# A change to a kernel

A Trainium2 kernel in Tile. Each change is traced through the code before it is run; then its result is given, and at the end why.

## The inputs

From the reference program:

~~~python
D_MODEL = 1024
BATCH = 1
SEQ = 256
DEPTH = 2
N_MIXERS = 2
EPS = 1e-6
LRU_WIDTH = 1280
LRU_BLOCKS = 10
LRU_BLOCK_W = LRU_WIDTH // LRU_BLOCKS
LRU_CONV = 4
LRU_C = 8.0
N_HEADS = 16
HEAD_DIM = 64
N_KV = 4
GROUP = N_HEADS // N_KV
N_BRANCH = 3
CMP_BLOCK = 32
CMP_STRIDE = 16
CMP_HIDDEN = 256
SEL_BLOCK = 64
N_SELECT = 8
WINDOW = 512
Q_BLOCK = 64
FORCED_BONUS = 1e4
NEG = -1e30
Q_COLS = N_HEADS * HEAD_DIM
KV_COLS = 2 * N_KV * HEAD_DIM
NSA_IN = Q_COLS + N_BRANCH * KV_COLS + N_BRANCH * N_HEADS
D_FF = 3072
FFN_CONV = 3
GRID_W = 64
CTX_LEN = 256
CONV_W = 512
CONV_K = 31
NA_HEADS = 8
NA_W = NA_HEADS * HEAD_DIM
NA_KH_MAX = 8
NA_KW = 16
NA_QCW = 16
NA_KCW = 32
NA_NCB = GRID_W // NA_QCW
GQA_Q_HEADS = 8
GQA_KV_HEADS = 2
GQA_Q_W = GQA_Q_HEADS * HEAD_DIM
GQA_KV_W = GQA_KV_HEADS * HEAD_DIM
Q_BLOCK_2 = 128
FFN_HIDDEN = ((8 * D_MODEL + 767) // 768) * 256
ROPE_THETA = 10000.0
NEG_2 = -1e30
IN_WIDTH = sum(IN_SPLITS)
_drawn_inputs = setup_inputs
def setup_inputs(seed=0):
    out = dict(first_inputs(seed))
    for name, value in second_inputs(seed + 1).items():
        if name != "x":
            out[name + "_2"] = value
    return out
def setup_inputs(seed=0):
    import zlib
    import numpy as np
    out = dict(_drawn_inputs(seed))
    spreads = {}
    factors = {'lru_gate_b': 3.116,
     'nsa_cmp_b1': 8.0,
     'ffn_conv_b': 3.666,
     'b_mod_2': 4.288,
     'norm1_g_2': 6.2,
     'norm2_g_2': 2.696,
     'conv_b_2': 8.0,
     'conv_ln_g_2': 6.082,
     'conv_ln_b_2': 8.0,
     'na_rpb_2': 8.0,
     'q_norm_g_2': 8.0,
     'k_norm_g_2': 8.0}
    for name, (base, spread) in spreads.items():
        noise = np.random.default_rng([zlib.crc32(name.encode()), seed]).standard_normal(out[name].shape)
        drawn = base * np.exp(spread * noise) if base else spread * noise
        out[name] = __import__('jax').numpy.asarray(drawn.astype(out[name].dtype))
    for name, factor in factors.items():
        out[name] = (out[name] * factor).astype(out[name].dtype)
    return out
~~~

## The kernel

This version passes the check below. Parts that the changes do not touch are left out, as marked.

~~~python
import numpy as np
import concourse.bass as bass
import concourse.tile as tile
from concourse import mybir
F32 = mybir.dt.float32
F32R = mybir.dt.float32r
AF = mybir.ActivationFunctionType
ALU = mybir.AluOpType
PSUM = bass.MemoryType.PSUM
EPS = 1e-6
NEG = -1e30
T = 256
NH = 16
SLOPES = [2.0 ** (-8.0 * (i + 1) / NH) for i in range(NH)]
# ... lines 15 to 32 left out
def head_order():
    return [((2 * p + hf) * 4 + r) for p in range(2) for r in range(4) for hf in range(2)]
def constants():
# ... lines 36 to 50 left out
    qs = np.zeros((128, 8), np.float32)
    ho = head_order()
    for i in range(8):
        for hf in range(2):
# ... lines 55 to 65 left out
    tt = np.arange(256)
# ... lines 67 to 69 left out
        hf, w = dd // 32, dd % 32
# ... lines 71 to 94 left out
def pack(inp):
# ... lines 96 to 168 left out
    for l in range(2):
        w = g["w_in_2"][l]
        a, nq_, nk_, nv, gq_, gk_, gv, gt = 0, 1024, 1536, 2048, 2560, 3072, 3200, 3328
        tiles = tcols(gk_, 1)
# ... lines 173 to 185 left out
        br = np.stack([g["w_conv_out_2"][l], g["w_na_out_2"][l], g["w_gqa_out_2"][l][gro]])
# ... lines 187 to 192 left out
def build(tc, A, out, stop=99):
# ... lines 194 to 196 left out
    copy = nc.scalar.copy
    mm = nc.tensor.matmul
    tt = nc.vector.tensor_tensor
    stt = nc.vector.scalar_tensor_tensor
    ts = nc.vector.tensor_scalar
    AX = mybir.AxisListType.X
    def pool(name, bufs=1, side="left", **kw):
        return tc.tile_pool(name=name, bufs=bufs, side=side, reuse_waits="tile", **kw)
    with ExitStack() as es:
        cp = es.enter_context(pool("cp"))
        wp = es.enter_context(pool("wp"))
        sp = es.enter_context(pool("sp"))
# ... lines 209 to 217 left out
        def V(name, i, n=1):
            o = VEC[name][0] + i
            return vec[:, o:o + n]
# ... lines 221 to 228 left out
        def wtile(ap, w=1024):
            raw = wp.tile([128, 1024], F32, name="raw", tag="raw", bufs=3)
            nc.sync.dma_start(raw[:, :w], ap)
            h = wp.tile([128, 1024], F32R, name="wh", tag="wh", bufs=4)
            l = wp.tile([128, 1024], F32R, name="wl", tag="wl", bufs=4)
            copy(h[:, :w], raw[:, :w])
            tt(l[:, :w], raw[:, :w], h[:, :w].bitcast(F32), op=ALU.subtract)
            return h[:, :w], l[:, :w]
        def mview(ch, k):
            return [c.rearrange("p (k c) -> p k c", k=k) for c in ch]
        def mtile(ap):
            return mview(wtile(ap), 8)
        def mm3(ps, w, xx, start, stop):
# ... lines 242 to 247 stand in the diff
        def bc(ap, n):
            return ap.unsqueeze(1).to_broadcast([ap.shape[0], n, ap.shape[1]])
        def v2(ps):
            return ps.rearrange("p (a t) -> p a t", a=2)
        def rsqrt_small(pl, src, n, scale, nm):
            r = pl.tile([128, n], F32, name=nm, bufs=2)
            v = pl.tile([128, n], F32, name=nm + "v", bufs=2)
            t = pl.tile([128, n], F32, name=nm + "t", bufs=2)
            act(r, src, AF.Sqrt, scale=scale, bias=epst)
            ts(v, src, scale, EPS, op0=ALU.mult, op1=ALU.add)
            nc.vector.reciprocal(r, r)
            tt(t, r, r, op=ALU.mult)
            tt(t, t, v, op=ALU.mult)
            ts(t, t, -0.5, 1.5, op0=ALU.mult, op1=ALU.add)
            tt(r, r, t, op=ALU.mult)
            return r
        def col_sums(ps, o, src, first, last, ncols=T):
            for t in range(ncols // 128):
                mm(ps[:, o + 2 * t:o + 2 * t + 2], src[:, 128 * t:128 * t + 128], one2, start=first and t == 0,
                   stop=last, skip_group_check=True)
        def spread(ps, r, c0, ntok, first=True):
            for t in range(ntok):
                mm(ps[:, 128 * t:128 * t + 128], r[:, c0 + 2 * t:c0 + 2 * t + 1].to_broadcast([128, 128]), ident,
                   start=first and t == 0, stop=True, skip_group_check=True)
# ... lines 272 to 274 left out
        def mm_ps(nm="mm"):
            return pmm.tile([128, 512], F32, name=nm, tag="mm", bufs=3)
        def ac_ps(nm="ac"):
            return pmm.tile([128, 512], F32, name=nm, tag="ac", bufs=4)
        xgh = p1.tile([128, 8, T], F32R, name="xgh")
        xgl = p1.tile([128, 8, T], F32R, name="xgl")
        xs = (xgh, xgl)
        class Norm:
            def __init__(self, gname, gi):
                self.g, self.gi = gname, gi
                self.ps = mm_ps("nps")
            def pair(self, i):
                for k in (2 * i, 2 * i + 1):
                    g = V(self.g, self.gi + k)
                    act(xgh[:, k], x[:, k], AF.Identity, scale=g)
                    stt(xgl[:, k], x[:, k], g, xgh[:, k].bitcast(F32), op0=ALU.mult, op1=ALU.subtract)
                sq = sp.tile([128, 2, T], F32, name="sq", bufs=2)
# ... lines 292 to 302 left out
        def out_proj(acc, ws, ys, first, last, on_pair=None):
# ... lines 304 to 324 left out
        def modulation():
# ... lines 326 to 333 left out
            def steps(l):
                for g in range(3):
# ... lines 336 to 345 left out
                    pt = pmm.tile([128, 512], F32, name="gm", tag="gm", bufs=1)
# ... lines 347 to 355 left out
        with pool("lru") as lp:
# ... lines 357 to 399 left out
            def gate_w(i):
                n = 1024 if i < 2 else 512
                raw = wp.tile([128, 1024], F32, name="raw", tag="raw", bufs=3)
# ... lines 403 to 459 left out
            for j in range(5):
# ... lines 461 to 463 left out
                ws = [wtile(A["lru_out"][2 * j + kk]) for kk in range(2)]
# ... lines 465 to 474 left out
        def conv_ffn(l, nm, next_norm):
            with pool(f"ffn{l}") as fp:
# ... lines 477 to 483 left out
                for j in range(13):
                    cur = None
                    if j < 12:
                        pab = []
                        for h in range(2):
                            ps = mm_ps("pab")
                            for i in range(2):
                                proj(ps[:, i * T:i * T + T], mtile(A[f"ffn_in{l}"][4 * j + 2 * h + i]), xs, first=i == 0)
                            pab.append(ps)
                        ap = apads[j % 2]
                        tt(ap[:, :, 2:258], v2(pab[0]), bc(nm.rstd, 2), op=ALU.mult)
                        cv = fp.tile([128, 2, T], F32, name="cv", bufs=2)
                        for i in range(2):
                            f = 2 * j + i
                            act(cv[:, i], ap[:, i, 2:258], AF.Identity, scale=V("ffn_cw", 72 * l + 48 + f),
                                bias=V("ffn_cb", 24 * l + f))
                            for k in range(2):
                                stt(cv[:, i], ap[:, i, k:k + T], V("ffn_cw", 72 * l + 24 * k + f), cv[:, i],
                                    op0=ALU.mult, op1=ALU.add)
                        act(cv, cv, AF.Gelu_apprx_tanh)
                        tt(cv, cv, bc(nm.rstd, 2), op=ALU.mult)
                        tt(cv, v2(pab[1]), cv, op=ALU.mult)
                        fh = fp.tile([128, 2, T], F32R, name="fh", bufs=2)
                        fl = fp.tile([128, 2, T], F32R, name="fl", bufs=2)
                        copy(fh, cv)
                        tt(fl, cv, fh.bitcast(F32), op=ALU.subtract)
                        cur = (fh, fl)
                    if prev is not None:
                        ws = [wtile(A[f"ffn_out{l}"][2 * (j - 1) + kk]) for kk in range(2)]
                        if j == 12:
                            nxt = next_norm()
                        out_proj(acc, ws, [[a[:, kk] for a in prev] for kk in range(2)], j == 1, j == 12,
                                 nxt and nxt.pair)
                    prev = cur
                nxt.finish()
            return nxt
        nm = conv_ffn(0, nm, lambda: Norm("nsa_g", 0))
        if stop == 2:
            return finish()
        with pool("nsa") as np_, ExitStack() as ph:
            px = ph.enter_context(pool("nsx"))
            rtok = nm.tok
            hrtok = np_.tile([128, 4], F32, name="hrtok")
            ts(hrtok, rtok, 0.5, None, op0=ALU.mult)
            w2 = np_.tile([128, 256], F32, name="w2")
            b1t = np_.tile([1, 512], F32, name="b1t")
            on64 = np_.tile([1, 64], F32, name="on64")
# ... lines 531 to 540 stand in the diff
            nc.gpsimd.memset(blk, 0.0)
            hz = px.tile([128, 2, 2, 4, 32], F32, name="hz")
            nc.gpsimd.memset(hz, 0.0)
            def in_pair(t0):
                ps = mm_ps()
                for i in range(2):
                    proj(ps[:, i * T:i * T + T], mtile(A["nsa_in"][t0 + i]), xs, first=i == 0)
                return ps
            for kv in range(2):
                ps = in_pair(2 * kv)
                st = px.tile([128, 2, T], F32, name="st", bufs=2)
                tt(st, v2(ps), bc(nm.rstd, 2), op=ALU.mult)
                bk = px.tile([128, 2, 2, T], F32, name=f"bk{kv}")
                for hf in range(2):
                    src = st[hf * 64:hf * 64 + 64]
# ... lines 556 to 558 left out
                pos = V("cmp_pos", 16 * kv, 16)
                dst = blk[:, kv].rearrange("p j (g c) -> p j g c", g=4)
                for hf in range(2):
                    pp = pos[:, 8 * hf:8 * hf + 8].unsqueeze(2).unsqueeze(3).to_broadcast([128, 8, 4, 15])
                    tt(dst[:, 8 * hf:8 * hf + 8, :, 0:15], v[:, :, :, hf:hf + 15, 0], pp, op=ALU.add)
            ph_ps = ac_ps("ph")
            def compress_part(q):
                w1 = []
                for kv in range(2):
                    raw = px.tile([128, 1024], F32, name="w1r", bufs=3)
                    nc.sync.dma_start(raw, A["cmp_w1"][kv, q])
                    w1.append(raw.rearrange("p (j c) -> p j c", j=4))
                for j in range(4):
                    for kv in range(2):
                        mm(ph_ps[kv * 64:kv * 64 + 64, 0:T], blk[:, kv, 4 * q + j], w1[kv][:, j],
                           start=q == 0 and j == 0, stop=False, skip_group_check=True)
            def keys(br):
# ... lines 576 to 585 stand in the diff
                pv = [mm_ps(f"pv{q}") for q in range(2)]
                for k0, nk in ((0, 3), (3, 3), (6, 2)):
                    ch = mview(wtile(A["nsa_v"][br, :, 280 * k0:280 * (k0 + nk)], 280 * nk), nk)
                    for q in range(2):
                        n = slice(q * 128, q * 128 + 128)
                        for k in range(nk):
                            kk = k0 + k
                            mm(pv[q][:, :280], xgh[:, kk, n], ch[0][:, k], start=kk == 0, stop=False)
                            mm(pv[q][:, :280], xgh[:, kk, n], ch[1][:, k], start=False, stop=False)
                            mm(pv[q][:, :280], xgl[:, kk, n], ch[0][:, k], start=False, stop=kk == 7)
                for q in range(2):
                    act(vs[:, q, br], pv[q][:, 0:T], AF.Identity, scale=rtok[:, 2 * q:2 * q + 1])
                    act(gts[:, q, 24 * br:24 * br + 24], pv[q][:, T:280], AF.Tanh, scale=hrtok[:, 2 * q:2 * q + 1])
            qf = np_.tile([128, 8, T], F32, name="qf")
            qh = np_.tile([128, 8, T], F32R, name="qh")
            ql = np_.tile([128, 8, T], F32R, name="ql")
            def queries(j):
                ps = in_pair(8 + 2 * j)
                for i in range(2):
                    m = 2 * j + i
                    stt(qf[:, m], ps[:, i * T:i * T + T], C("qsc", m, m + 1), nm.rstd, op0=ALU.mult, op1=ALU.mult)
                s = slice(2 * j, 2 * j + 2)
                copy(qh[:, s], qf[:, s])
                tt(ql[:, s], qf[:, s], qh[:, s].bitcast(F32), op=ALU.subtract)
# ... lines 610 to 621 left out
            ts(gts, gts, 1.0, 0.5, op0=ALU.add, op1=ALU.mult)
            for kv in range(2):
                mm(ph_ps[kv * 64:kv * 64 + 64, 0:T], on64, b1t[:, kv * T:kv * T + T],
                   start=False, stop=True, skip_group_check=True)
            hid = px.tile([128, T], F32, name="hid")
            act(hid, ph_ps[:, 0:T], AF.Gelu_apprx_tanh)
            pt = ac_ps("pt")
# ... lines 629 to 642 left out
            for hf in range(2):
                r = slice(hf * 64, hf * 64 + 64)
                nc.vector.tensor_copy(kcz[r, :, hf * 16:hf * 16 + 16], pkv[r, :, hf])
            vc = np_.tile([128, 2, 64], F32, name="vc")
            pvc = ac_ps("pvc")
            for p in range(2):
                for i in range(2):
                    mm(pvc[:, p * 64:p * 64 + 64], hz[:, i, p].rearrange("p a b -> p (a b)"),
                       w2[:, 128 + i * 64:192 + i * 64], start=i == 0, stop=i == 1)
            copy(vc, pvc[:, 0:128].rearrange("p (a b) -> p a b", a=2))
# ... lines 653 to 657 left out
            def cmp_attention(p):
                hs = slice(8 * p, 8 * p + 8)
                for q in range(2):
                    psc = ac_ps("psc")
                    for i in range(4):
                        mm(psc[:, 32 * i:32 * i + 32], qf[:, 4 * p + i, q * 128:q * 128 + 128], kcz[:, p],
                           start=True, stop=True)
                    sc = pa_.tile([128, 8, 16], F32, name="sc", bufs=2)
                    tt(sc, psc[:, 0:128].rearrange("p (h c) -> p h c", h=8),
                       bc(C("cmpd", 16 * q, 16 * q + 16), 8), op=ALU.add)
                    tt(sc, sc, C("slp", 8 * p, 8 * p + 8).unsqueeze(2).to_broadcast([128, 8, 16]), op=ALU.mult)
                    mx = pa_.tile([128, 8], F32, name="cmx", bufs=2)
                    nc.vector.tensor_reduce(mx, sc, axis=AX, op=ALU.max)
                    tt(sc, sc, mx.unsqueeze(2).to_broadcast([128, 8, 16]), op=ALU.subtract)
                    act(sc, sc, AF.Exp)
                    nc.vector.tensor_reduce(mx, sc, axis=AX, op=ALU.add)
                    nc.vector.reciprocal(mx, mx)
                    tt(mx, mx, gts[:, q, hs], op=ALU.mult)
                    tt(sc, sc, bc(C("cmpm", 16 * q, 16 * q + 16), 8), op=ALU.mult)
                    tt(pcz[:, q, p, :, 0:16], sc, mx.unsqueeze(2).to_broadcast([128, 8, 16]), op=ALU.mult)
                    ptc = ac_ps("ptc")
                    for i in range(2):
                        nc.tensor.transpose(ptc[:, 128 * i:128 * i + 128],
                                            pcz[:, q, p, 4 * i:4 * i + 4].rearrange("p a b -> p (a b)"), ident)
                    copy(pct[:, 2 * p:2 * p + 2, q * 128:q * 128 + 128], ptc[:, 0:256].rearrange("p (a b) -> p a b", a=2))
            dist = C("dist")
# ... lines 684 to 711 stand in the diff
                        act(p0[:, hf, br], p0[:, hf, br], AF.Exp, bias=mx[:, hf, 0, br:br + 1],
                            accum_out=ls[:, hf, 0, br:br + 1])
                        act(p1_[:, hf, br], p1_[:, hf, br], AF.Exp, bias=mx[:, hf, 1, br:br + 1],
                            accum_out=ls[:, hf, 1, br:br + 1])
                nc.vector.reciprocal(ls, ls)
                gv = gts.rearrange("p q (b h) -> p q b h", b=3)[:, :, 1:3, 2 * i:2 * i + 2]
                tt(ls, ls, gv.rearrange("p q b h -> p h q b"), op=ALU.mult)
                tt(p0, p0, ls[:, :, 0].unsqueeze(3).to_broadcast([128, 2, 2, 128]), op=ALU.mult)
                for hf in range(2):
                    tt(p1_[:, hf], p1_[:, hf], ls[:, hf, 1].unsqueeze(2).to_broadcast([128, 2, T]), op=ALU.mult)
                pta = pa_.tile([128, 2, 2, T], F32, name="pta", bufs=2)
                ptb = pa_.tile([128, 2, 2, 128], F32, name="ptb", bufs=2)
                tb = ac_ps("tb")
                for hf in range(2):
                    ta = ac_ps("ta")
                    for br in range(2):
                        nc.tensor.transpose(ta[:, br * T:br * T + 128], p0[:, hf, br], ident)
                        nc.tensor.transpose(ta[:, br * T + 128:br * T + T], p1_[:, hf, br, 0:128], ident)
                        nc.tensor.transpose(tb[:, hf * 256 + br * 128:hf * 256 + br * 128 + 128],
                                            p1_[:, hf, br, 128:256], ident)
                    copy(pta[:, hf], v2(ta))
                copy(ptb, tb.rearrange("p (a b t) -> p a b t", a=2, b=2))
                po = ac_ps("po")
                for kt in range(2):
                    for br in range(2):
                        for hf in range(2):
                            c = slice((2 * p + hf) * 64, (2 * p + hf) * 64 + 64)
                            n = slice(128 * kt, T)
                            mm(po[hf * 64:hf * 64 + 64, n], vs[:, kt, br, c], (ptb if kt else pta)[:, hf, br],
                               start=kt == 0 and br == 0, stop=False, skip_group_check=True)
                for hf in range(2):
                    r0 = 32 * (2 * (i % 2) + hf)
                    mm(po[hf * 64:hf * 64 + 64, 0:T], vc[r0:r0 + 32, p], pct[r0:r0 + 32, i // 2],
                       start=False, stop=True, skip_group_check=True)
                copy(qh[:, i], po[:, 0:T])
                tt(ql[:, i], po[:, 0:T], qh[:, i].bitcast(F32), op=ALU.subtract)
# ... lines 748 to 752 left out
            for j in range(4):
                ws = [wtile(A["nsa_out"][2 * j + kk]) for kk in range(2)]
# ... lines 755 to 772 left out
                t = sp.tile([128, T], F32, name="nt", bufs=2)
# ... lines 774 to 776 left out
        class Stats:
# ... lines 778 to 780 left out
            def tile(self, k):
                sq = sp.tile([128, 2, T], F32, name="sq", bufs=2)[:, 0]
                act(sq, self.src[:, k], AF.Square)
                col_sums(self.ps, 0, sq, k == 0, k == 7)
# ... lines 785 to 788 left out
        class FinalNorm:
            def __init__(self):
                self.ps = mm_ps("fps")
            def pair(self, i):
                for k in (2 * i, 2 * i + 1):
                    g = V("fin_g", k)
                    sq = sp.tile([128, 2, T], F32, name="sq", bufs=2)
                    s1, s2 = sq[:, 0], sq[:, 1]
# ... lines 797 to 811 left out
        with pool("cx0", side="right") as c0:
            cx = c0.tile([128, 8, T], F32, name="cx0")
            nc.sync.dma_start(cx, A["ctxT"])
            st = Stats(cx, ac_ps)
            for k in range(8):
                st.tile(k)
# ... lines 818 to 821 left out
        def mm_ps(nm="mm"):
            turn[0] += 1
            if turn[0] % 4 == 0:
                return pmm.tile([128, 512], F32, name=nm, tag="gm", bufs=1)
            return pmm.tile([128, 512], F32, name=nm, tag="mm", bufs=3)
# ... lines 827 to 830 left out
        def out_group(aps, ys, l, gate, streams, N, last):
            stats = {}
            nk = len(ys)
# ... lines 834 to 846 left out
            ws = [mview(wtile(a), nk) for a in aps]
# ... lines 848 to 861 left out
        def modulation_rows(gd, l):
            sc = []
            for s in range(2):
                cb = gd.tile([128, 1024], F32, name=f"cb{s}")
# ... lines 866 to 882 left out
        def layer(l):
            nq = 2 if l == 0 else 1
            NQ = nq * T
# ... lines 886 to 889 left out
            v3 = lambda a: a.rearrange("p (s t) -> p s t", s=nq)
            e_tg, e_of, e_la, e_oh = ExitStack(), ExitStack(), ExitStack(), ExitStack()
            tgp = e_tg.enter_context(pool(f"tg{l}", side="right"))
            ofp = e_of.enter_context(pool(f"of{l}"))
            of = [ofp.tile([128, 4, NQ], F32, name=f"of{b}") for b in range(3)]
            la = e_la.enter_context(pool(f"la{l}"))
            y = of[0]
            cwh = la.tile([128, 124], F32, name="cwh")
            ts(cwh, V("cw", 124 * l, 124), 0.5, None, op0=ALU.mult)
            pk = ac_ps("gk")
# ... lines 900 to 902 left out
            pv = [mm_ps(f"pv{q}") for q in range(4)]
            def v_mm(pv, qs_, chs):
                for q in qs_:
                    n = slice(q * 128, q * 128 + 128)
                    for (k0, nk), c in zip(V_PIECES, chs):
                        for k in range(nk):
                            kk = k0 + k
                            mm(pv[q][:, :320], hh[:, kk, n], c[0][:, k], start=kk == 0, stop=False)
                            mm(pv[q][:, :320], hh[:, kk, n], c[1][:, k], start=False, stop=False)
                            mm(pv[q][:, :320], hl[:, kk, n], c[0][:, k], start=False, stop=kk == 7)
            proj(pk[:, T:512], ch, hs, n=slice(T, 512))
            v_mm(pv, (2, 3), vch)
            proj(pk[:, 0:T], ch, hs, n=slice(0, T), first=False)
            v_mm(pv, (0, 1), vch)
            for q in (2, 3, 0, 1):
                copy(vv[:, q, 0:320], pv[q][:, 0:320])
            with pool(f"gq{l}") as gp:
                raw = gp.tile([128, 5, 512], F32, name="raw5")
                pss = ac_ps("pss")
                first = [True]
                def head_sums(i, n, ps):
                    copy(raw[:, i, 0:n], ps[:, 0:n])
                    sq = gp.tile([128, 512], F32, name="hsq", bufs=1)
                    act(sq[:, 0:n], ps[:, 0:n], AF.Square)
                    for t in range(n // 128):
                        o = 8 * i + 2 * t
                        mm(pss[:, o:o + 2], sq[:, 128 * t:128 * t + 128], C("bones"), start=first[0], stop=True,
                           skip_group_check=True)
                        first[0] = False
                head_sums(0, 512, pk)
                for i in range(1, 5):
# ... lines 934 to 944 stand in the diff
                    rq = sp.tile([128, 40], F32, name="rq0")
                    r_ = rsqrt_small(sp, pss[:, 0:8], 8, 1.0 / 64, "rk")
                    nc.vector.tensor_copy(rq[:, 0:8], r_)
                    r_ = rsqrt_small(sp, pss[:, 8:40].rearrange("p (i t) -> p i t", i=4)[:, :, 0:4], 16, 1.0 / 64, "rq")
                    nc.vector.tensor_copy(rq[:, 8:40].rearrange("p (i t) -> p i t", i=4)[:, :, 0:4],
                                          r_.rearrange("p (i t) -> p i t", i=4))
                def head_norm(i):
                    n = 512 if i == 0 else NQ
                    rw = raw[:, i, 0:n]
                    pb = ac_ps("hn")
                    for t in range(n // 128):
                        o = 8 * i + 2 * t
                        for hf in range(2):
                            mm(pb[hf * 64:hf * 64 + 64, 128 * t:128 * t + 128],
                               rq[:, o + hf:o + hf + 1].to_broadcast([128, 64]), ident,
                               start=t == 0, stop=True, skip_group_check=True)
                    stt(rw, rw, V("kn", l) if i == 0 else qg8, pb[:, 0:n], op0=ALU.mult, op1=ALU.mult)
                    pr = ac_ps("pr")
                    mm(pr[:, 0:T], C("rotm"), raw[:, i, 0:T], start=True, stop=True)
                    t = gp.tile([128, 512], F32, name="hsq", bufs=1)
                    tt(t[:, 0:T], pr[:, 0:T], C("sin"), op=ALU.mult)
# ... lines 966 to 975 stand in the diff
                pv = [mm_ps(f"pv{q}") for q in range(4)]
                v_mm(pv, range(4), vch)
                for q in range(4):
                    copy(vv[:, q, 320:640], pv[q][:, 0:320])
                ups = []
                for c in range(4):
                    u = la.tile([128, nq, 286], F32, name=f"up{c}")
                    nc.gpsimd.memset(u, 0.0)
                    ups.append(u)
                    pa = tile_proj(5 + 2 * c, NQ, mm_ps("ca"))
                    pb = tile_proj(6 + 2 * c, NQ, mm_ps("cb"))
                    th = la.tile([128, 512], F32, name="pp", bufs=3)
                    act(th[:, 0:NQ], pb[:, 0:NQ], AF.Tanh, scale=0.5)
                    stt(u[:, :, 15:15 + T], v3(th[:, 0:NQ]), 1.0, v3(pa[:, 0:NQ]), op0=ALU.add, op1=ALU.mult)
                tgs = {}
                def gate(m, b):
                    if (m, b) in tgs:
                        return
                    ps = tile_proj(21 + 3 * m + b, NQ, mm_ps("pg"))
                    t = tgp.tile([128, NQ], F32, name="tg", bufs=6 if nq == 2 else 12)
                    act(t, ps[:, 0:NQ], AF.Tanh, scale=0.5)
                    tgs[m, b] = t
                fill = [(m, b) for m in range(4) for b in range(3)][:6 if nq == 2 else 12]
                def filler(n):
# ... lines 1000 to 1016 stand in the diff
                                    nc.vector.tensor_tensor_reduce(
                                        p[:, 0:T], s[:, 0:T], bias[:, q, hf], 1.0, -3e38,
                                        op0=ALU.add, op1=ALU.max, accum_out=sm[:, 0:1])
                                    nc.vector.tensor_reduce(sm[:, 1:2], s[:, T:512], axis=AX, op=ALU.max)
                                    ts(sm[:, 2:3], sm[:, 0:1], sm[:, 1:2], -1.0, op0=ALU.max, op1=ALU.mult)
                                    act(p[:, 0:T], p[:, 0:T], AF.Exp, bias=sm[:, 2:3], accum_out=sm[:, 3:4])
                                    act(p[:, T:512], s[:, T:512], AF.Exp, bias=sm[:, 2:3], accum_out=sm[:, 4:5])
                                    tt(sm[:, 5:6], sm[:, 3:4], sm[:, 4:5], op=ALU.add)
                                else:
                                    nc.vector.tensor_reduce(sm[:, 1:2], s[:, 0:nk], axis=AX, op=ALU.max)
# ... lines 1027 to 1039 stand in the diff
                            for hf in range(2):
                                c = vcols[hf]
                                mm(po[hf * 64:hf * 64 + 64, 0:T], vv[:, k, c:c + 64], pts[hf][:, k - k0],
                                   start=k == k0, stop=k == 3, skip_group_check=True)
                        copy(o[:, st * T:st * T + T], po[:, 0:T])
                for i in range(4):
                    qh = gp.tile([128, NQ], F32R, name="gqh", bufs=1)
# ... lines 1047 to 1070 stand in the diff
                    act(qh, ps[:, 0:NQ], AF.Copy, scale=0.125)
                    stt(ql, ps[:, 0:NQ], 0.125, qh.bitcast(F32), op0=ALU.mult, op1=ALU.subtract)
                    return qh, ql
                nxt = na_proj(0)
                for i in range(4):
                    bias = gp.tile([128, 2, 2, T], F32, name="rpb", bufs=1)
                    nc.sync.dma_start(bias, A["rpb"][l, i])
                    cur = nxt
# ... lines 1079 to 1120 stand in the diff
            ol = [ohp.tile([128, 4, NQ], F32R, name=f"ol{b}") for b in range(3)]
            for b in (2, 1, 0):
                for c in range(4):
                    copy(oh[b][:, c], of[b][:, c])
                    tt(ol[b][:, c], of[b][:, c], oh[b][:, c].bitcast(F32), op=ALU.subtract)
            e_of.close()
            nonlocal cxp
            if l == 0:
                cxp = es.enter_context(pool("cx"))
                cxt = cxp.tile([128, 8, T], F32, name="cx")
                nc.sync.dma_start(cxt, A["ctxT"])
                streams[1:] = [cxt]
            sts = streams[:nq]
            with pool(f"mg{l}") as mp:
                for grp in range(2):
                    ys = []
                    for pr in (2 * grp, 2 * grp + 1):
                        ym = mp.tile([128, 2, NQ], F32, name="ym", bufs=1)
                        for b in (2, 1, 0):
                            w = mview(wtile(A[f"w_br{l}"][pr, b]), 4)
                            for mi in range(2):
                                gate(2 * pr + mi, b)
                                tg = tgs[2 * pr + mi, b]
                                pb = ac_ps("pb")
                                for k in range(4):
                                    mm3(pb[:, 0:NQ], [c[:, k, mi * 128:mi * 128 + 128] for c in w],
                                        (oh[b][:, k], ol[b][:, k]), k == 0, k == 3)
                                if b == 2:
                                    stt(ym[:, mi], tg, 1.0, pb[:, 0:NQ], op0=ALU.add, op1=ALU.mult)
                                else:
                                    stt(tg, tg, 1.0, pb[:, 0:NQ], op0=ALU.add, op1=ALU.mult)
                                    tt(ym[:, mi], ym[:, mi], tg, op=ALU.add)
                        yh = mp.tile([128, 2, NQ], F32R, name="yh", bufs=2)
                        yl = mp.tile([128, 2, NQ], F32R, name="yl", bufs=2)
                        act(yh, ym, AF.Copy, scale=0.5)
                        stt(yl, ym, 0.5, yh.bitcast(F32), op0=ALU.mult, op1=ALU.subtract)
                        ys += [(yh[:, i], yl[:, i]) for i in range(2)]
                    st = out_group([A[f"w_out{l}"][4 * grp + k] for k in range(4)], ys, l, 16, sts, NQ, grp == 1)
            e_oh.close()
            e_tg.close()
            with pool(f"gd{l}") as gd, pool(f"ff{l}") as fp:
# ... lines 1162 to 1165 left out
                for nf in (4, 4, 4, 4, 2, 4):
# ... lines 1167 to 1189 left out
                    st = out_group(aps, [(gh[:, k], gl[:, k]) for k in range(nf)], l, 40, sts, NQ, f0 == 22)
            return st
        streams = [x]
        st = layer(0)
# ... lines 1194 to 1199 left out
        st = layer(1)
# ... lines 1201 to 1205 left out
def kernel(**inputs):
# ... lines 1207 to 1211 left out
    for name, a in d.items():
        a = np.ascontiguousarray(a)
        arrays[f"in_{name}"] = a
        A[name] = nc.dram_tensor(f"in_{name}", a.shape, mybir.dt.from_np(a.dtype), kind="ExternalInput").ap()
# ... lines 1216 to 1221 left out
~~~

## The check

Each version is built for the chip and then run in the instruction-level simulator with its race detector on. The run must end, and the outputs must be finite and agree with the reference within bounds. A version can fail by a data race, a semaphore race, a deadlock, NaN or inf, wrong values, a read of memory that it has not written, or a refusal by the build. The simulator fills memory that was never written with NaN and refuses most reads of bytes that still belong to an earlier tile. Tile gives a tile its slot at its first write; tiles of one tag take their slots in the order in which the code first writes them, while other ready work may be reordered; a deadlock over slots is found when the kernel is built. The race detector takes semaphore waits and drains, with what follows from them, as order. Queue order serves between TensorE's matmuls and transposes, except in the row-tile case below; on another engine it does not order a compute instruction's write after an earlier compute instruction's read, whatever the distance. It also counts as data races, when nothing orders them, two engines on one PSUM bank and 32-partition quadrant, reads included; two matmuls from different row tiles of one tiling mode into one bank and quadrant; and two Pool instructions in which different Q7 cores both read or both write the same 16 partitions, the cores being counted from each operand's start partition. A wait on an engine's compute instruction covers its earlier compute instructions. Most reads of SBUF or PSUM bytes last written under another tensor's name are refused, padding included.

## Change 1, to the kernel above

~~~diff
--- before.py
+++ after.py
@@ -242,6 +242,11 @@
             mm(ps, w[0], xx[0], start=start, stop=False, skip_group_check=True)
             mm(ps, w[0], xx[1], start=False, stop=False, skip_group_check=True)
             mm(ps, w[1], xx[0], start=False, stop=stop, skip_group_check=True)
+        def mm3_halves(pss, ws, xs, first=True):
+            for j, (a, b) in enumerate(((0, 0), (0, 1), (1, 0))):
+                for hf in range(2):
+                    r = slice(hf * 64, hf * 64 + 64)
+                    mm(pss[hf], ws[a][r], xs[b][r], start=first and j == 0, stop=j == 2, skip_group_check=True)
         def proj(ps, ch, xs, n=slice(0, T), first=True):
             for k in range(8):
                 mm3(ps, [c[:, k] for c in ch], [a[:, k, n] for a in xs], first and k == 0, k == 7)
@@ -531,10 +536,8 @@
             nc.sync.dma_start(w2, A["cmp_w2"])
             nc.sync.dma_start(b1t, A["cmp_b1"])
             nc.gpsimd.memset(on64, 1.0)
-            kzh = np_.tile([128, 4, 2, T], F32R, name="kzh")
-            kzl = np_.tile([128, 4, 2, T], F32R, name="kzl")
-            nc.gpsimd.memset(kzh.bitcast(F32), 0.0)
-            nc.gpsimd.memset(kzl.bitcast(F32), 0.0)
+            kzh = np_.tile([128, 2, 2, T], F32R, name="kzh")
+            kzl = np_.tile([128, 2, 2, T], F32R, name="kzl")
             kcz = np_.tile([128, 2, 32], F32, name="kcz")
             nc.gpsimd.memset(kcz, 0.0)
             blk = px.tile([128, 2, 16, 64], F32, name="blk")
@@ -576,10 +579,8 @@
                 ps = in_pair(4 + 2 * br)
                 kf = px.tile([128, 2, T], F32, name="kf")
                 tt(kf, v2(ps), bc(nm.rstd, 2), op=ALU.mult)
-                for hf in range(2):
-                    r = slice(hf * 64, hf * 64 + 64)
-                    copy(kzh[r, hf::2, br], kf[r])
-                    tt(kzl[r, hf::2, br], kf[r], kzh[r, hf::2, br].bitcast(F32), op=ALU.subtract)
+                copy(kzh[:, :, br], kf)
+                tt(kzl[:, :, br], kf, kzh[:, :, br].bitcast(F32), op=ALU.subtract)
             vs = np_.tile([128, 2, 2, T], F32, name="vs")
             gts = np_.tile([128, 2, 48], F32, name="gts")
             def values(br):
@@ -684,28 +685,24 @@
             qs = (qh, ql)
             def attention(i):
                 p = i // 4
-                s0 = mm_ps("s0")
-                s1 = []
-                for hf in range(2):
-                    g = 2 * p + hf
-                    mm3(s0[:, hf * 256:hf * 256 + 256], [a[:, i, 0:128] for a in qs],
-                        [a[:, g, :, 0:128] for a in (kzh, kzl)], hf == 0, True)
-                    s1.append(mm_ps("s1"))
-                    mm3(s1[hf], [a[:, i, 128:256] for a in qs],
-                        [a[:, g].rearrange("p a t -> p (a t)") for a in (kzh, kzl)], True, True)
                 p0 = pa_.tile([128, 2, 2, 128], F32, name="p0", bufs=3)
                 p1_ = pa_.tile([128, 2, 2, T], F32, name="p1", bufs=3)
                 mx = pa_.tile([128, 2, 2, 2], F32, name="mx", bufs=3)
                 ls = pa_.tile([128, 2, 2, 2], F32, name="ls", bufs=3)
-                for hf in range(2):
-                    sl = SLOPES[head_order()[2 * i + hf]]
-                    for br in range(2):
+                for br in range(2):
+                    ss = [mm_ps("s") for _ in range(2)]
+                    kt = (kzh[:, p, br], kzl[:, p, br])
+                    mm3_halves([s[:, 0:T] for s in ss], [a[:, i, 128:256] for a in qs], kt)
+                    mm3_halves([s[:, T:T + 128] for s in ss], [a[:, i, 0:128] for a in qs],
+                               [a[:, 0:128] for a in kt], first=False)
+                    for hf in range(2):
+                        sl = SLOPES[head_order()[2 * i + hf]]
                         nc.vector.tensor_tensor_reduce(
-                            p0[:, hf, br], s0[:, hf * 256 + br * 128:hf * 256 + br * 128 + 128], dist[:, 128:256],
+                            p1_[:, hf, br], ss[hf][:, 0:T], dist,
+                            sl, -3e38, op0=ALU.add, op1=ALU.max, accum_out=mx[:, hf, 1, br:br + 1])
+                        nc.vector.tensor_tensor_reduce(
+                            p0[:, hf, br], ss[hf][:, T:T + 128], dist[:, 128:256],
                             sl, -3e38, op0=ALU.add, op1=ALU.max, accum_out=mx[:, hf, 0, br:br + 1])
-                        nc.vector.tensor_tensor_reduce(
-                            p1_[:, hf, br], s1[hf][:, br * T:br * T + T], dist,
-                            sl, -3e38, op0=ALU.add, op1=ALU.max, accum_out=mx[:, hf, 1, br:br + 1])
                 ts(mx, mx, -1.0, None, op0=ALU.mult)
                 for hf in range(2):
                     for br in range(2):
@@ -934,11 +931,7 @@
                     head_sums(i, NQ, tile_proj(i, NQ, mm_ps("gq")))
                 qg8 = gp.tile([128, 1], F32, name="qg8")
                 ts(qg8, V("qn", l), 0.125, None, op0=ALU.mult)
-                gkz = []
-                for hf in range(2):
-                    gkz.append((gp.tile([128, 512], F32R, name=f"gkh{hf}"), gp.tile([128, 512], F32R, name=f"gkl{hf}")))
-                    for a in gkz[hf]:
-                        nc.gpsimd.memset(a.bitcast(F32), 0.0)
+                gkz = [gp.tile([128, 512], F32R, name=f"gk{i}") for i in range(2)]
                 if nq == 2:
                     rq = rsqrt_small(sp, pss[:, 0:40], 40, 1.0 / 64, "rq")
                 else:
@@ -966,10 +959,8 @@
                     tt(raw[:, i, 0:T], raw[:, i, 0:T], C("cos"), op=ALU.mult)
                     tt(raw[:, i, 0:T], raw[:, i, 0:T], t[:, 0:T], op=ALU.add)
                 head_norm(0)
-                for hf in range(2):
-                    r = slice(hf * 64, hf * 64 + 64)
-                    copy(gkz[hf][0][r], raw[r, 0])
-                    tt(gkz[hf][1][r], raw[r, 0], gkz[hf][0][r].bitcast(F32), op=ALU.subtract)
+                copy(gkz[0], raw[:, 0])
+                tt(gkz[1], raw[:, 0], gkz[0].bitcast(F32), op=ALU.subtract)
                 for i in range(1, 5):
                     head_norm(i)
                 vch = [mview(wtile(A[f"w_v{l}"][1, :, 320 * k0:320 * (k0 + n)], 320 * n), n) for k0, n in V_PIECES]
@@ -1000,17 +991,55 @@
                     for _ in range(n):
                         if fill:
                             gate(*fill.pop(0))
-                def attend(qs, kz, vcols, o, bias):
+                def conv_branch():
+                    for c in range(4):
+                        yc = v3(y[:, c])
+                        act(yc, ups[c][:, :, 0:T], AF.Identity, scale=cwh[:, c:c + 1], bias=V("cb", 4 * l + c))
+                        for k in range(1, 31):
+                            stt(yc, ups[c][:, :, k:k + T], cwh[:, 4 * k + c:4 * k + c + 1], yc,
+                                op0=ALU.mult, op1=ALU.add)
+                            yield
+                    nt = NQ // 128
+                    pm = ac_ps("pm")
+                    for c in range(4):
+                        col_sums(pm, 0, y[:, c], c == 0, c == 3, NQ)
+                    mt = la.tile([128, 8], F32, name="mt")
+                    ts(mt[:, 0:2 * nt], pm[:, 0:2 * nt], -1.0 / 512, None, op0=ALU.mult)
+                    pn = ac_ps("pn")
+                    spread(pn, mt, 0, nt)
+                    pq = ac_ps("pq")
+                    for c in range(4):
+                        tt(y[:, c], pn[:, 0:NQ], y[:, c], op=ALU.add)
+                        sq = la.tile([128, 512], F32, name="pp", bufs=3)
+                        act(sq[:, 0:NQ], y[:, c], AF.Square)
+                        col_sums(pq, 0, sq, c == 0, c == 3, NQ)
+                        yield
+                    r = rsqrt_small(sp, pq[:, 0:2 * nt], 2 * nt, 1.0 / 512, "rl")
+                    pr = ac_ps("prl")
+                    spread(pr, r, 0, nt)
+                    hg = la.tile([128, 8], F32, name="hg")
+                    ts(hg[:, 0:4], V("ln_g", 4 * l, 4), 0.5, None, op0=ALU.mult)
+                    ts(hg[:, 4:8], V("ln_b", 4 * l, 4), 0.5, None, op0=ALU.mult)
+                    for c in range(4):
+                        tt(y[:, c], pr[:, 0:NQ], y[:, c], op=ALU.mult)
+                        sq = la.tile([128, 512], F32, name="pp", bufs=3)
+                        act(sq[:, 0:NQ], y[:, c], AF.Tanh, scale=hg[:, c:c + 1], bias=hg[:, 4 + c:5 + c])
+                        ts(y[:, c], y[:, c], hg[:, c:c + 1], hg[:, 4 + c:5 + c], op0=ALU.mult, op1=ALU.add)
+                        stt(y[:, c], sq[:, 0:NQ], 1.0, y[:, c], op0=ALU.add, op1=ALU.mult)
+                        yield
+                conv = conv_branch()
+                def attend(qs, ks_, vcols, o, bias, pace):
                     for st in range(nq):
                         ks = slice(0, 512) if st == 0 else slice(T, 512)
                         nk = 512 if st == 0 else T
-                        pts = []
-                        for hf in range(2):
-                            pt = la.tile([128, 4, T], F32, name="pt", bufs=3)
-                            for q in range(2):
-                                n0 = st * T + q * 128
-                                s = mm_ps("s")
-                                mm3(s[:, 0:nk], [a[:, n0:n0 + 128] for a in qs], [a[:, ks] for a in kz[hf]], True, True)
+                        nkt = nk // 128
+                        pts = [la.tile([128, 4, T], F32, name="pt", bufs=3) for _ in range(2)]
+                        for q in range(2):
+                            n0 = st * T + q * 128
+                            ss = [mm_ps("s") for _ in range(2)]
+                            mm3_halves([s[:, 0:nk] for s in ss], [a[:, n0:n0 + 128] for a in qs], [a[:, ks] for a in ks_])
+                            for hf in range(2):
+                                s = ss[hf]
                                 p = la.tile([128, 512], F32, name="pp", bufs=3)
                                 sm = la.tile([128, 8], F32, name="sm", bufs=6)
                                 if bias is not None and st == 0:
@@ -1027,13 +1056,15 @@
                                     ts(sm[:, 2:3], sm[:, 1:2], -1.0, None, op0=ALU.mult)
                                     act(p[:, 0:nk], s[:, 0:nk], AF.Exp, bias=sm[:, 2:3], accum_out=sm[:, 5:6])
                                 nc.vector.reciprocal(sm[:, 6:7], sm[:, 5:6])
-                                ts(p[:, 0:nk], p[:, 0:nk], sm[:, 6:7], None, op0=ALU.mult)
+                                done = ts(p[:, 0:nk], p[:, 0:nk], sm[:, 6:7], None, op0=ALU.mult)
+                                with tc.issue_after(done.ins):
+                                    for _ in range(pace):
+                                        next(conv, None)
                                 tp = ac_ps("tp")
-                                nkt = nk // 128
                                 for k in range(nkt):
                                     nc.tensor.transpose(tp[:, k * 128:k * 128 + 128], p[:, k * 128:k * 128 + 128], ident)
-                                copy(pt[:, 0:nkt, q * 128:q * 128 + 128], tp[:, 0:nk].rearrange("p (k t) -> p k t", k=nkt))
-                            pts.append(pt)
+                                copy(pts[hf][:, 0:nkt, q * 128:q * 128 + 128],
+                                     tp[:, 0:nk].rearrange("p (k t) -> p k t", k=nkt))
                         po = ac_ps("po")
                         k0 = 0 if st == 0 else 2
                         for k in range(k0, 4):
@@ -1047,24 +1078,15 @@
                     ql = gp.tile([128, NQ], F32R, name="gql", bufs=1)
                     copy(qh, raw[:, 1 + i, 0:NQ])
                     tt(ql, raw[:, 1 + i, 0:NQ], qh.bitcast(F32), op=ALU.subtract)
-                    attend((qh, ql), gkz, [256, 576], of[2][:, i], None)
+                    attend((qh, ql), gkz, [256, 576], of[2][:, i], None, 3 if nq == 2 else 5)
                     filler(1)
             with pool(f"na{l}") as gp:
-                kzs = []
-                for b in range(2):
-                    kk = [(gp.tile([128, 512], F32R, name=f"nkh{b}{hf}"), gp.tile([128, 512], F32R, name=f"nkl{b}{hf}"))
-                          for hf in range(2)]
-                    for pr_ in kk:
-                        for a in pr_:
-                            nc.gpsimd.memset(a.bitcast(F32), 0.0)
-                    kzs.append(kk)
+                kzs = [[gp.tile([128, 512], F32R, name=f"nk{b}{i}") for i in range(2)] for b in range(2)]
                 def na_proj(i):
                     ps = tile_proj(13 + 2 * i, 512, mm_ps("nk"))
                     kz = kzs[i % 2]
-                    for hf in range(2):
-                        r = slice(hf * 64, hf * 64 + 64)
-                        copy(kz[hf][0][r], ps[r, 0:512])
-                        tt(kz[hf][1][r], ps[r, 0:512], kz[hf][0][r].bitcast(F32), op=ALU.subtract)
+                    copy(kz[0], ps)
+                    tt(kz[1], ps, kz[0].bitcast(F32), op=ALU.subtract)
                     ps = tile_proj(14 + 2 * i, NQ, mm_ps("nq"))
                     qh = gp.tile([128, NQ], F32R, name="nqh", bufs=2)
                     ql = gp.tile([128, NQ], F32R, name="nql", bufs=2)
@@ -1079,42 +1101,11 @@
                     if i < 3:
                         nxt = na_proj(i + 1)
                     c0 = (i // 2) * 320 + (i % 2) * 128
-                    attend(cur, kzs[i % 2], [c0, c0 + 64], of[1][:, i], bias)
+                    attend(cur, kzs[i % 2], [c0, c0 + 64], of[1][:, i], bias, 2 if nq == 2 else 4)
                     filler(1)
+            for _ in conv:
+                pass
             filler(12)
-            with pool(f"cv{l}") as cv:
-                for c in range(4):
-                    yc = v3(y[:, c])
-                    act(yc, ups[c][:, :, 0:T], AF.Identity, scale=cwh[:, c:c + 1], bias=V("cb", 4 * l + c))
-                    for k in range(1, 31):
-                        stt(yc, ups[c][:, :, k:k + T], cwh[:, 4 * k + c:4 * k + c + 1], yc, op0=ALU.mult, op1=ALU.add)
-                nt = NQ // 128
-                pm = ac_ps("pm")
-                for c in range(4):
-                    col_sums(pm, 0, y[:, c], c == 0, c == 3, NQ)
-                mt = cv.tile([128, 8], F32, name="mt")
-                ts(mt[:, 0:2 * nt], pm[:, 0:2 * nt], -1.0 / 512, None, op0=ALU.mult)
-                pn = ac_ps("pn")
-                spread(pn, mt, 0, nt)
-                sq = cv.tile([128, NQ], F32, name="lsq", bufs=2)
-                pq = ac_ps("pq")
-                for c in range(4):
-                    tt(y[:, c], pn[:, 0:NQ], y[:, c], op=ALU.add)
-                    sq = cv.tile([128, NQ], F32, name="lsq", bufs=2)
-                    act(sq, y[:, c], AF.Square)
-                    col_sums(pq, 0, sq, c == 0, c == 3, NQ)
-                r = rsqrt_small(sp, pq[:, 0:2 * nt], 2 * nt, 1.0 / 512, f"rl")
-                pr = ac_ps("prl")
-                spread(pr, r, 0, nt)
-                hg = cv.tile([128, 8], F32, name="hg")
-                ts(hg[:, 0:4], V("ln_g", 4 * l, 4), 0.5, None, op0=ALU.mult)
-                ts(hg[:, 4:8], V("ln_b", 4 * l, 4), 0.5, None, op0=ALU.mult)
-                for c in range(4):
-                    tt(y[:, c], pr[:, 0:NQ], y[:, c], op=ALU.mult)
-                    sq = cv.tile([128, NQ], F32, name="lsq", bufs=2)
-                    act(sq, y[:, c], AF.Tanh, scale=hg[:, c:c + 1], bias=hg[:, 4 + c:5 + c])
-                    ts(y[:, c], y[:, c], hg[:, c:c + 1], hg[:, 4 + c:5 + c], op0=ALU.mult, op1=ALU.add)
-                    stt(y[:, c], sq, 1.0, y[:, c], op0=ALU.add, op1=ALU.mult)
             e_la.close()
             ohp = e_oh.enter_context(pool(f"oh{l}", side="right"))
             oh = [ohp.tile([128, 4, NQ], F32R, name=f"oh{b}") for b in range(3)]
~~~

### Trace

**1. The hunks, in order.**
- `mm3_halves`: six matmuls alternating operand partitions 0:64 and 64:128, one PSUM tile per half.
- `kzh`, `kzl` shrink to `[128, 2, 2, T]`; two memsets go.
- `keys`: whole-partition copy and subtract.
- NSA `attention`: `s0`, `s1` become two `mm` tiles per branch, columns 0:256 and 256:384.
- `gkz`, `kzs`: unpadded hi/lo tiles, memsets removed, filled on all partitions.
- `conv_branch`: the convolution as a generator, using tags `ac` (4 slots) and `pp` (3 slots); pool `cv` goes.
- `attend`: loops q outer, hf inner; both `pts` declared first; `pace` steps of `conv` under `tc.issue_after`.
- `for _ in conv` drains the rest.

**2. Row tiles and banks.** Do the halves meet in one bank? Half 0 starts at partition 0 and half 1 at 64, so they are different row tiles. The Trainium skill, "PSUM — Partial Sum Buffer", says different row tiles must not reach one bank at once. `ss = [mm_ps("s") for _ in range(2)]` gives two live tiles, and `pss[hf]` sends each half to its own. On slot reuse a bank may pass from half 0 to half 1. The new first write waits for the release of the old tile, whose last readers (VectorE or ScalarE) waited on the old matmuls. A semaphore chain orders them. Operands are float32r in SBUF, both starting at partition `hf*64`, with outputs of 256, 128 or 512 columns, within one bank.

**3. `first=False` in NSA.** Is stale data added in columns 256:384? The first call issues j=0 with `start=True` into each tile's columns 0:256, on 128 output partitions. The same page says this clears the bits of the whole bank on the written quadrants. The second call's j=0 finds columns 256:384 clear and overwrites; j=1 and j=2 accumulate. It writes only columns 256:384, so columns 0:256 keep their sums.

**4. NSA values.** Before, group `g = 2p+hf` held `kf[r, p]` on rows r and zeros elsewhere, since `hf::2` selects groups hf and hf+2. The 128-row contraction equalled the one over rows r. Now `kzh[:, p, br][r]` is that same block. For i=5, p=1: queries 128:256 against all keys go with `dist`, and queries 0:128 against keys 0:128 go with `dist[:, 128:256]`, as before. Slope and `mx` indices are unchanged. `keys(br)` writes all 128 partitions of `[:, :, br]`, so the memsets covered nothing still read. Slots with `mm` at 3: br=0 takes two, br=1 takes the third and waits for `ss[0]` of br=0, which is released after two reduces that need no `mm` slot.

**5. Unpadded `gkz`, `kzs`.** `copy(gkz[0], raw[:, 0])` writes 128×512, and `head_sums(0, 512, pk)` wrote that source. `copy(kz[0], ps)` reads a whole tile projected at width 512. The removed Pool memsets took with them only write-after-write waits. `na_proj(i+1)` writes `kzs[(i+1)%2]` while `attend` reads `kzs[i%2]`, and the tracked write-after-read orders the reuse. In `attend`, `ss` draws from three `mm` slots and one `gm` slot, and each tile is read within its own q trip.

**6. Pacing, layer 0 (nq=2).** The generator has 4×30=120 tap yields, 4 yields (121–124) with `pn`, `pq` live, and 4 yields (125–128). An `attend` has 2×2×2=8 iterations. GQA gives 4×8×3=96 steps and NA gives 16 per call: 112 after i=0, 128 after i=1. In i=1, stream 0 makes steps 113–120, then `po` is written and copied. Stream 1 runs:
- q0, hf0: step 121 writes `pm`, `mt`, `pn`, `pq` (c=0); step 122; then `tp`.
- q0, hf1: steps 123–124; `tp`. All four reads of `pn` are traced.
- q1, hf0: step 125 reads `pq`, writes `pr`; step 126; `tp`.
- q1, hf1: steps 127–128; `tp`; then `po`.

`pm` is released after `mt`. At most two long-lived tiles and one `tp` are needed together, three of four `ac` slots. Later `next(conv, None)` calls return None.

**7. Pacing, layer 1 (nq=1).** Four iterations per call. GQA gives 4×4×5=80 steps, and NA gives 16 per call: 96, 112, 128. In i=2 the iterations make steps 113–116, 117–120, 121–124 and 125–128. Each tail phase opens and finishes inside one iteration, so no conv PSUM tile waits across a `tp`, except `pq` from 124 to 125. That holds one slot.

**8. Slot order on `ac`.** Could a slot wait close a cycle? Write order in layer 0 is `pm, pn, pq, tp1, tp2, pr, tp3, tp4, po`. With free-pool allocation step 6 suffices. Counting four back instead: `tp2` follows `pm`, `pr` follows `pn` (released at step 124), `tp3` follows `pq` (released at 125), `tp4` follows `tp1`, `po` follows `tp2`. Every releasing read is traced before the write that needs it.

**9. Slots on `pp`.** `p` is live from its first write until the transposes traced after the conv steps. Meanwhile two to four `sq` tiles are written. Layer 1, third iteration: `p, sq0, sq1, sq2, sq3`. `sq2` comes three writes after `p`, whose transposes need `done` and a `tp` slot. With free-pool allocation `sq2` takes the slot of `sq0`, released by its `col_sums`. If it waited for `p` instead, `tp` would have to be written first. `tp` follows `pq` in tag order, and `pq`'s first write needs only `sq0`. `pm` is free by then, so the scheduler can place the transposes ahead of the later `col_sums`. No cycle forms in either reading.

**10. `issue_after` edges.** Each edge runs from a later-traced VectorE instruction back to `done`, so all edges point forward in trace order. `done` depends on nothing in the steps it precedes. The taps of `y` stay a read-after-write chain under Tile's waits.

**11. New operands.** `col_sums(pq, 0, sq, ..., NQ)` reads columns below NQ, which `act(sq[:, 0:NQ], ...)` wrote. `mt`, `hg` are read only where written. `tt(y, pn, y)` has one PSUM input. `y` is `of[0]`, while attention writes `of[2]` and `of[1]`. `pts[hf][:, 0:nkt]` is filled over both q trips before `po` reads index `k - k0`, which runs 0..3 or 0..1. `pts` first writes go hf0, hf1; with 3 slots the next pair waits on `po` matmuls traced earlier.

**12. Space.** `la` gains 64 bytes of data per partition for `mt`, `hg`. The `gq` pool loses 4 KiB, `na` loses 8 KiB, NSA loses 8 KiB, and `cv` disappears. The `rl` tiles in `sp` keep their names and sizes.

**13. Weighing.** No step reached a fault. The riskiest new access is the pair of row-tile matmuls running together, closed by `ss = [mm_ps("s") for _ in range(2)]`. Next come the shared `pp` and `ac` slots under interleaving, closed in steps 8 and 9. The Trainium skill does not say whether 64-row float32r tiles carry a further restriction, and the printed lines break no stated rule. The version should pass.

Verdict before the run: it passes the check (chance of passing: 72 in 100).

### Result

The version passed the check.

## Why change 1 passed

A near version failed with a data race:

~~~text
PsumBankConflict: PSUM bank conflict (core 0): PE WRITE(s0_4850) and the earlier PE WRITE(s0_4850) both use PSUM bank 0, partitions 0-31, and nothing orders them: the earlier instruction is PE instruction #3111 and engine PE is only synchronized with PE instructions through #3100. PSUM collision: two Tensor Engine matmuls from different row tiles (stationary operands at SBUF partitions 0 and 64, tiling mode 64x128) write the same PSUM bank quadrant (partitions 0-127 and 0-127) without ordering. The PE array runs different row tiles of one tiling mode concurrently; on trn2 this is NRT error 1004 (PSUM_COLLISION) at 4 or more fp32 columns per matmul and silently wrong sums at 1-2 columns.
[cut]
~~~

From that version to this one:

~~~diff
--- before.py
+++ after.py
@@ -243,9 +243,9 @@
             mm(ps, w[0], xx[1], start=False, stop=False, skip_group_check=True)
             mm(ps, w[1], xx[0], start=False, stop=stop, skip_group_check=True)
-        def mm3_halves(pss, ws, xs):
+        def mm3_halves(pss, ws, xs, first=True):
             for j, (a, b) in enumerate(((0, 0), (0, 1), (1, 0))):
                 for hf in range(2):
                     r = slice(hf * 64, hf * 64 + 64)
-                    mm(pss[hf], ws[a][r], xs[b][r], start=j == 0, stop=j == 2, skip_group_check=True)
+                    mm(pss[hf], ws[a][r], xs[b][r], start=first and j == 0, stop=j == 2, skip_group_check=True)
         def proj(ps, ch, xs, n=slice(0, T), first=True):
             for k in range(8):
@@ -686,25 +686,22 @@
             def attention(i):
                 p = i // 4
-                s0 = mm_ps("s0")
-                s1 = [mm_ps("s1") for _ in range(2)]
-                mm3_halves(s1, [a[:, i, 128:256] for a in qs],
-                           [a[:, p].rearrange("p a t -> p (a t)") for a in (kzh, kzl)])
-                for hf in range(2):
-                    r = slice(hf * 64, hf * 64 + 64)
-                    mm3(s0[:, hf * 256:hf * 256 + 256], [a[r, i, 0:128] for a in qs],
-                        [a[r, p, :, 0:128] for a in (kzh, kzl)], hf == 0, True)
                 p0 = pa_.tile([128, 2, 2, 128], F32, name="p0", bufs=3)
                 p1_ = pa_.tile([128, 2, 2, T], F32, name="p1", bufs=3)
                 mx = pa_.tile([128, 2, 2, 2], F32, name="mx", bufs=3)
                 ls = pa_.tile([128, 2, 2, 2], F32, name="ls", bufs=3)
-                for hf in range(2):
-                    sl = SLOPES[head_order()[2 * i + hf]]
-                    for br in range(2):
+                for br in range(2):
+                    ss = [mm_ps("s") for _ in range(2)]
+                    kt = (kzh[:, p, br], kzl[:, p, br])
+                    mm3_halves([s[:, 0:T] for s in ss], [a[:, i, 128:256] for a in qs], kt)
+                    mm3_halves([s[:, T:T + 128] for s in ss], [a[:, i, 0:128] for a in qs],
+                               [a[:, 0:128] for a in kt], first=False)
+                    for hf in range(2):
+                        sl = SLOPES[head_order()[2 * i + hf]]
                         nc.vector.tensor_tensor_reduce(
-                            p0[:, hf, br], s0[:, hf * 256 + br * 128:hf * 256 + br * 128 + 128], dist[:, 128:256],
+                            p1_[:, hf, br], ss[hf][:, 0:T], dist,
+                            sl, -3e38, op0=ALU.add, op1=ALU.max, accum_out=mx[:, hf, 1, br:br + 1])
+                        nc.vector.tensor_tensor_reduce(
+                            p0[:, hf, br], ss[hf][:, T:T + 128], dist[:, 128:256],
                             sl, -3e38, op0=ALU.add, op1=ALU.max, accum_out=mx[:, hf, 0, br:br + 1])
-                        nc.vector.tensor_tensor_reduce(
-                            p1_[:, hf, br], s1[hf][:, br * T:br * T + T], dist,
-                            sl, -3e38, op0=ALU.add, op1=ALU.max, accum_out=mx[:, hf, 1, br:br + 1])
                 ts(mx, mx, -1.0, None, op0=ALU.mult)
                 for hf in range(2):
~~~

Removing the zero padding turns each half's 128-row contraction into a 64-row one whose operands start at partition 0 or 64, so the two halves are different row tiles. The rule is in the message and in the Trainium skill, "PSUM — Partial Sum Buffer": different row tiles may not write one bank at the same time, and queue order does not separate them.

The near version kept one tile, `s0 = mm_ps("s0")`, and wrote `s0[:, hf * 256:hf * 256 + 256]` from `a[r, i, 0:128]` for both halves. The columns were disjoint, but the bank and quadrants were the same. The message names two PE writes to `s0_4850`, bank 0, with stationary operands at partitions 0 and 64 and output partitions 0-127 for both. The original kernel also wrote both halves into `s0`. There the zero-padded `kzh` and `kzl` let every matmul span all 128 rows, so queue order served.

In the passing version `ss = [mm_ps("s") for _ in range(2)]` and `pss[hf]` give each half its own live tile, hence its own bank. The query block that lived in `s0` moves to `s[:, T:T + 128]` of the same half's tile. With `first=False` it carries no start, and its first matmul overwrites where the first call's `start=True` cleared the bank's bits. No run on a chip is shown.

The trace in hindsight. Step 2 decided it: one PSUM tile per row tile, the property the near version lacked. Step 3 closed the `first=False` risk, and the step counts in 6 and 7 recount correctly. The four-back count of step 8 also recounts correctly. Step 5 is false in saying that the removed memsets took only write-after-write waits with them: the old score matmuls read the zero halves that those memsets wrote, so read-after-write waits went too. The new matmuls read no such bytes, so the verdict is not touched. Step 9 took both readings of slot allocation; the build found no cycle. Step 5 relied on `tile_proj`, which is left out. The result settles that builder and simulator accept 64-row float32r matmuls.

To carry over. When a change replaces a zero-padded 128-row matmul by slices starting at partitions 0 and 64, list every PSUM tile each half writes and check that no quadrant of a bank receives both halves unordered; disjoint columns of one bank do not separate them.
